# A change to a kernel

A Trainium2 kernel in raw Bass. Each change is traced through the code before it is run; then its result is given, and at the end why.

## The inputs

From the reference program:

~~~python
D_MODEL = 2048
BATCH = 1
SEQ = 512
DEPTH = 1
MEM_LEN = 256
A_HEADS = 6
A_HEAD_DIM = 128
A_KV_RANK = 256
IDX_HEADS = 16
IDX_DIM = 64
TOPK_MAX = 256
Q_BLOCK = 128
B_HEADS = 12
B_KV_HEADS = 2
B_HEAD_DIM = 64
WINDOW = 128
BAND_BLOCK = 128
C_HEADS = 4
C_HEAD_DIM = 128
NUM_BUCKETS = 32
MAX_DISTANCE = 128
EPS = 1e-6
A_WIDTH = A_HEADS * A_HEAD_DIM
B_WIDTH = B_HEADS * B_HEAD_DIM
B_KV_WIDTH = B_KV_HEADS * B_HEAD_DIM
C_WIDTH = C_HEADS * C_HEAD_DIM
N_BRANCH = 3
IN_SIZES = (A_WIDTH, A_KV_RANK, IDX_HEADS * IDX_DIM, IDX_DIM, IDX_HEADS, A_WIDTH,
            B_WIDTH, B_KV_WIDTH, B_KV_WIDTH, B_WIDTH,
            C_WIDTH, C_WIDTH,
            N_BRANCH * D_MODEL)
IN_COLS = sum(IN_SIZES)
HEAD_DIM = 64
MIX_WIDTH = D_MODEL
N_HEADS_A = (MIX_WIDTH // 2) // HEAD_DIM
N_HEADS_B = (MIX_WIDTH // 2) // HEAD_DIM
WIDTH_A = N_HEADS_A * HEAD_DIM
WIDTH_B = N_HEADS_B * HEAD_DIM
IN_WIDTH = 4 * WIDTH_A + 4 * WIDTH_B
T5_MAX_DISTANCE = 1024
GRID_W = 64
NA_ROWS = 8
def setup_inputs(seed=0):
    out = dict(first_inputs(seed))
    for name, value in second_inputs(seed + 1).items():
        if name != "x":
            out[name + "_2"] = value
    return out
def setup_inputs(seed=0):
    import zlib
    import numpy as np
    out = dict(_drawn_inputs(seed))
    spreads = {}
    factors = {'norm_g': 4.299,
     'kv_norm_g': 8.0,
     'idx_k_ln_g': 7.492,
     'idx_k_ln_b': 8.0,
     'q_norm_a': 8.0,
     'k_norm_a': 8.0,
     'q_norm_b': 8.0,
     'k_norm_b': 8.0,
     'sinks_b': 27.52,
     'mem_norm_g': 8.0,
     'q_norm_c': 8.0,
     'k_norm_c': 8.0,
     'gate_bias': 8.0,
     't5_bias_2': 7.757,
     'na_rpb_2': 6.154,
     'ln_bias_2': 2.842}
    for name, (base, spread) in spreads.items():
        noise = np.random.default_rng([zlib.crc32(name.encode()), seed]).standard_normal(out[name].shape)
        drawn = base * np.exp(spread * noise) if base else spread * noise
        out[name] = __import__('jax').numpy.asarray(drawn.astype(out[name].dtype))
    for name, factor in factors.items():
        out[name] = (out[name] * factor).astype(out[name].dtype)
    return out
~~~

## The kernel

This version passes the check below. Parts that the changes do not touch are left out, as marked.

~~~python
from contextlib import ExitStack
import numpy as np
import concourse.bass as bass
from concourse import mybir
F32 = mybir.dt.float32
F32R = mybir.dt.float32r
ACT = mybir.ActivationFunctionType
ALU = mybir.AluOpType
AX = mybir.AxisListType
P = 128
D, T, MEM = 2048, 512, 256
KT = D // P
TB = T // P
# ... lines 14 to 19 left out
ALPHA = 2.0 ** 0.25
# ... lines 21 to 28 left out
G_UP, G_WO, G_IN2, G_OUT2 = 52, 60, 68, 100
# ... lines 30 to 37 left out
CON = {}
# ... lines 39 to 43 left out
BLK_START = (0, 8, 24, 32)
# ... lines 45 to 94 left out
def build_kernel(nc, wst, xt_in, mem_in, par_in, con_in, pos_in, tab1_in, tab2_in, rpb_in, lng_in, lnb_in, out):
    out_v = out.rearrange("a (b p) d -> (a b) p d", p=P)
    iq_d = nc.dram_tensor("iq_d", [8, P, T], F32).ap()
    q_d = nc.dram_tensor("q_d", [16, P, T], F32).ap()
    k_d = nc.dram_tensor("k_d", [16, P, T], F32).ap()
    v_d = nc.dram_tensor("v_d", [16, P, T], F32).ap()
# ... lines 101 to 107 stand in the diff
    v2_d = nc.dram_tensor("v2_d", [T, P], F32)
    rows_a = nc.dram_tensor("rows_a", [HEADS_A, COPIES, ROW_A], F32)
    rows_b = nc.dram_tensor("rows_b", [ITEMS_B, COPIES, 2 * ROW_B], F32)
    rows_2d = nc.dram_tensor("rows_2d", [HEADS_2, COPIES, ROW_2], F32)
    rows_n = nc.dram_tensor("rows_n", [HEADS_2, COPIES, ROW_2], F32)
    ctx = ExitStack()
    with ctx:
# ... lines 115 to 119 left out
        def sb_at(name, shape, at, dt=F32):
            return nc.alloc_sbuf_tensor_at(name, shape, dt, offset=at)
        def sem(name):
            return ctx.enter_context(nc.semaphore(name))
        KB = 1024
        W_AT, RA, RB, Y = region(48 * KB), region(64 * KB), region(64 * KB), region(0)
# ... lines 126 to 129 left out
        act_b = [sb_at(f"act_b{i}", [P, KT, T], RB + 32 * KB * i, F32R) for i in range(2)]
# ... lines 131 to 190 left out
        w_hi_x = [sb_at("w_hi_x0", [P, CK * GC], RA + 48 * KB, F32R), sb_at("w_hi_x1", [P, CK * GC], Y, F32R)]
        w_lo_x = [sb_at("w_lo_x0", [P, CK * GC], RA + 56 * KB, F32R), sb_at("w_lo_x1", [P, CK * GC], Y + 8 * KB, F32R)]
        last_hi_w = [w_hi[0], w_hi_x[0], w_hi_x[1], w_hi[1]]
        last_lo_w = [w_lo[0], w_lo_x[0], w_lo_x[1], w_lo[1]]
        stage = [sb_at(f"stage{i}", [P, 2, T], Y + 4 * KB * i) for i in range(2)]
        prob = sb_at("prob", [P, 4, T], Y + 8 * KB)
        prob_t = [sb_at(f"prob_t{i}", [P, 4, P], Y + 16 * KB + 2 * KB * i) for i in range(2)]
        o_st = [sb_at(f"o_st{i}", [P, T], Y + 20 * KB + 2 * KB * i) for i in range(2)]
        prob_t1 = prob_t + [sb_at(f"prob_t1{i}", [P, 4, P], RB + (30, 62)[i] * KB) for i in range(2)]
        rbc = sb_at("rbc", [P, T], Y + 16 * KB)
        rdiag = sb_at("rdiag", [P, TB, P], Y + 18 * KB)
        tr_h = [sb_at(f"tr_h{i}", [P, T], Y + 20 * KB + 2 * KB * i) for i in range(2)]
        sq_q = sb_at("sq_q", [P, 2, T], Y + 8 * KB)
        ssq_rows = sb_at("ssq_rows", [P, 256], Y + 10 * KB)
        th_g = sb_at("th_g", [P, 2, T], Y + 12 * KB)
        mixg = sb_at("mixg", [P, 3, 2, T], Y)
# ... lines 207 to 212 stand in the diff
        con = sb_at("con", [P, N_CON], s0 + 512)
        s1 = s0 + 512 + 4 * N_CON + 64
        s1 = -(-s1 // 64) * 64
        small_at = [s1]
        def small(name, shape):
# ... lines 218 to 251 left out
        ident = con[:, CON["ident"][0]:CON["ident"][1]]
        ones = con[:, CON["ones"][0]:CON["ones"][1]]
        aident = con[:, CON["aident"][0]:CON["aident"][1]]
        bank = [ctx.enter_context(nc.psum_tensor(f"bank{i}", [P, 512], F32)) for i in range(8)]
        w_loaded = [sem(f"w_loaded{i}") for i in range(2)]
        wm_loaded = [sem(f"mem_w_loaded{i}") for i in range(2)]
        hi_ready, lo_ready = sem("hi_ready"), sem("lo_ready")
        chunk_used = sem("chunk_used")
        ev_act, ev_dve = sem("ev_act"), sem("ev_dve")
# ... lines 261 to 312 left out
        xr_loaded = [sem(f"xr_loaded{i}") for i in range(2)]
        x1f_s, x1h_s, x1l_s = sem("x1_ready"), sem("x1_and_keys2_hi"), sem("x1_and_queries2_lo")
        x1_out = [sem(f"x1_out{i}") for i in range(2)]
        st_s, x1_scaled = sem("stats_ready"), sem("x1_scaled")
        blk_done = sem("out_block_psum")
# ... lines 318 to 324 stand in the diff
            act.wait_ge(chunk_used, c - 3 if early else c - 1)
            act.activation(w_hi[s][:], w_raw[s][:], ACT.Copy).then_inc(hi_ready, 1)
        def split_lo(dve, c, s):
            dve.wait_ge(hi_ready, c + 1)
            dve.tensor_tensor(w_lo[s][:], w_raw[s][:], w_hi[s][:].bitcast(F32), ALU.subtract).then_inc(lo_ready, 1)
# ... lines 330 to 338 left out
        def rows_t(pe, s, kts, act, banks, first_k=0, last_k=KT - 1):
# ... lines 340 to 352 left out
        def group_rows(pe, g, act, blocks, width, banks, w=GC, between=None):
            for s in range(2):
# ... lines 355 to 357 left out
                last.then_inc(chunk_used, 1)
# ... lines 359 to 416 left out
        def _(sp):
# ... lines 418 to 425 left out
            def x_pair(m):
                sp.dma_start(x_raw[:, 2 * m:2 * m + 2, :], xt_in[2 * m:2 * m + 2].rearrange("n p t -> p n t")).then_inc(x_s[m], 16)
            def first_piece(c, kt):
                cols = slice(512 * kt, 512 * kt + 512)
# ... lines 430 to 494 left out
        def _(pe):
# ... lines 496 to 726 left out
            def qk(kind, it, k, q, kk):
                tb = tb_of(k)
                if kind == "B":
                    c0 = BAND0(k)
# ... lines 731 to 826 left out
            def wo_group(i, s, last_tiles=False):
                g = 2 * i + (G_WO + s)
                pe.wait_ge(x1f_s, 4 * i + (2 * s + 2))
                for c in range(2):
# ... lines 831 to 835 left out
                    rows_t(pe, c, range(6, 8), act_a, (2 * s, 2 * s + 1)).then_inc(chunk_used, 1)
# ... lines 837 to 879 left out
            pe.wait_ge(x1f_s, 18)
            pe.wait_ge(x1h_s, 9)
            pe.wait_ge(x1l_s, 7)
            def beat(kind, before, step, pair, par):
                if pair == 0:
                    pe.wait_ge(ev_dve, evac_dve(step - 1, 0))
                    pe.wait_ge(x1l_s, step + 8)
# ... lines 887 to 899 left out
            def pair_step(step, par, kind, before, gemm=True):
                for cc in range(4):
# ... lines 902 to 904 left out
                    if cc % 2 == 0 and before:
                        if kind == "A2" or (before == "A2" and cc == 0):
                            pe.wait_ge(ev_act, evac_act(step, cc // 2 - 1))
                            pe.wait_ge(ev_dve, evac_dve(step, cc // 2 - 1))
                        elif before == "M2":
                            pe.wait_ge(ev_act, evac_act(step - 1, cc // 2))
                            pe.wait_ge(ev_dve, evac_dve(step - 1, cc // 2))
                    elif cc == 2 and kind:
                        pe.wait_ge(ev_act, evac_act(step, 0))
                        pe.wait_ge(ev_dve, evac_dve(step, 0))
                    chunk_ready(pe, 2 * g + cc % 2)
                    rows_t(pe, cc % 2, range(6), act_b, in2_banks(kind, cc))
                    if cc == 1 and not kind:
                        pe.wait_ge(x1h_s, 10)
                        pe.wait_ge(x1l_s, 8)
                    rows_t(pe, cc % 2, range(6, 8), act_b, in2_banks(kind, cc)).then_inc(chunk_used, 1)
            pair_step(0, 1, None, None)
            pair_step(1, 0, "A2", None)
            with pe.Fori(0, 3) as i:
# ... lines 924 to 927 left out
            with pe.Fori(0, 3) as i:
                pair_step(2 * i + 10, 1, "M2", "M2")
                pair_step(2 * i + 11, 0, "M2", "M2")
            def y_split(pe, k):
                for n, (k0, k1) in enumerate(PARTS_2):
# ... lines 933 to 935 left out
            def out_products(n_out, s, c, kts, blocks):
                for kt in kts:
                    k = CK // 2 * c + kt
                    if n_out == 0:
                        y_split(pe, k)
                    for b in blocks:
# ... lines 942 to 948 stand in the diff
                if 0 in kts:
                    chunk_ready(pe, 2 * G_OUT2 + c)
                out_products(0, 0, c, kts, (0, 1))
            pe.wait_ge(x1l_s, 24)
            pe.wait_ge(ev_dve, evac_dve(15, 0))
# ... lines 954 to 958 left out
            pe.wait_ge(ev_act, evac_act(15, 1))
            pe.wait_ge(ev_dve, evac_dve(15, 1))
# ... lines 961 to 963 left out
            for cc in range(2, 4):
                pv2("M2", 15, cc, 0)
            early_products(1, range(4))
            pe.wait_ge(l2_ready, 128)
            def out_group(n_out, s):
# ... lines 969 to 1004 stand in the diff
                for c in range(4):
                    if b == 0:
                        chunk_ready(pe, 2 * G_OUT2 + 12 + c)
                    for kt in range(CK // 2):
                        k = CK // 2 * c + kt
                        for n, (l, r) in enumerate(((0, last_hi_w), (1, last_hi_w), (0, last_lo_w))):
                            last = pe.matmul(dst[:], act_b[l][:, k, b * P:(b + 1) * P], wt(r[c], kt, 0, 2 * GC, 2 * GC),
                                             start=False, stop=(k == KT - 1 and n == 2),
                                             skip_group_check=True)
                last.then_inc(blk_done, 1)
        @block.scalar
        def _(act):
            for first, n in ((e_ready, 8), (pt_act, 4), (i_rel, 6), (x1h_s, 2), (ev_act, 3)):
                act.sem_inc(first, n)
            def copy(dst, src, **kw):
                return act.activation(dst, src, ACT.Copy, **kw)
# ... lines 1021 to 1023 left out
            def mem_hi(m, halves=(0, 1)):
                act.wait_ge(mem_s[m], 16)
                for n in halves:
                    act.activation(mem_t[0][:, 2 * m + n, :], mem_raw[:, m, n * MEM:(n + 1) * MEM], ACT.Identity,
                                   scale=pcol("mem_g", 2 * m + n)).then_inc(mh_s, 1)
            def first_split_hi(c, kt):
                cols = slice(512 * kt, 512 * kt + 512)
# ... lines 1031 to 1034 left out
                copy(hi_m[c][:, cols], raw_m[c][:, cols]).then_inc(first_hi if kt < 3 else hi_ready, 1)
# ... lines 1036 to 1044 left out
            def mem_out(kv):
                act.wait_ge(chunk_used, 4 * kv + 4)
                act.wait_ge(rs_s, 2)
                dst = (mem_kn, mem_vn)[kv]
                act.activation(dst[:, 1, :], bank[2 * kv + 1][:], ACT.Identity, scale=rstd[:, 2:3]).then_inc(ev_act, 1)
            def mem_split_hi(c):
                act.wait_ge((wm_loaded if c % 4 >= 2 else w_loaded)[c % 2], 16 * (c // 4) + 16)
                if c >= 4:
                    act.wait_ge(chunk_used, c - 3)
                copy(hi_m[c % 4][:], raw_m[c % 4][:]).then_inc(hi_ready, 1)
            def tr_hi(i):
                act.wait_ge(th_s, i + 1)
                if i == KT // 2:
                    act.wait_ge(chunk_used, 8)
                copy(act_a[0][:, i, :], tr_h[i % 2][:]).then_inc(tt_s, 1)
# ... lines 1060 to 1094 left out
            copy(ik_hi_w[:], w_raw[1][:]).then_inc(hi_ready, 1)
# ... lines 1096 to 1098 left out
            def summed(g):
                act.wait_ge(chunk_used, 2 * g + 2)
# ... lines 1101 to 1103 left out
            act.wait_ge(chunk_used, C_X + 4)
# ... lines 1105 to 1110 left out
            last.then_inc(ev_act, 1)
            split_hi(act, 14, 0)
            act.wait_ge(cf_s, 1)
            copy(ckv_t[0][:], ckv_f[:]).then_inc(sp_h, 1)
            act.wait_ge(w_loaded[1], 16 * 6)
            act.wait_ge(chunk_used, 12)
            copy(w_hi[1][:], w_raw[1][:]).then_inc(hi_ready, 1)
            act.wait_ge(chunk_used, C_IK + 2)
            copy(ik_f[:], bank[2][0:80, :]).then_inc(ev_act, 1)
            def kv_out(kind):
                for b in range(TB):
# ... lines 1122 to 1124 left out
                    else:
                        act.wait_ge(chunk_used, C_KVUP + kind + 1)
                    copy((v_nat if kind else k_nat)[:, b, 384:768], bank[KV_BANK[u % 2] + 1][:, 0:384]).then_inc(kv_act, 1)
# ... lines 1128 to 1199 left out
            def exp(kind, it, k, sink=None):
                u = 4 * it + k
                act.wait_ge(m_ready, u + 1)
                if kind == "B":
                    for e in range(2):
                        c0 = 256 * e + BAND0(k)
# ... lines 1206 to 1230 left out
            def part_hi(parts, p, loads):
                k0, k1 = parts[p]
                act.wait_ge(ol_s[p], 16 * loads)
                copy(act_b[0][:, k0:k1, :], o_raw[:, k0:k1, :]).then_inc(oh_s, 1)
# ... lines 1235 to 1259 left out
            def up_hi_out(j):
                act.wait_ge(up_ch, 5 * j + 5)
                copy(act_a[0][:, bass.ds(2 * j, 2), :], m_acc[:], scale=0.5).then_inc(up_hi, 1)
# ... lines 1263 to 1267 left out
            with act.Fori(0, 4) as i:
                for s in range(2):
                    g = 2 * i + (G_WO + s)
                    hi2(g)
                    act.wait_ge(x1f_s, 4 * i + (2 * s + 6))
                    copy(act_b[0][:, bass.ds(4 * i + 2 * s, 2), :], stage[s][:]).then_inc(x1h_s, 1)
# ... lines 1274 to 1280 left out
            def last_hi(k, par):
                act.wait_ge(o2_ready, k + 1)
                copy(act_b[0][:, k, :], o_st[par][:]).then_inc(oh_s, 1)
            def y_hi(p):
                k0, k1 = PARTS_2[p]
                act.wait_ge(y_loaded[Y_LOADS.index(p)], 32)
                copy(act_b[0][:, k0:k1, :], o_raw[:, k0:k1, :]).then_inc(oh_s, 1)
            def pair_step(step, par, kind, before, new, final=False):
                for cc in range(4):
# ... lines 1290 to 1295 left out
                    if new:
                        if not kind:
                            split_hi(act, 2 * g + (cc % 2 + 1), 1 - cc % 2)
                        if cc == 1:
# ... lines 1300 to 1303 left out
                            copy(dst, src).then_inc(ev_act, 1)
                        elif cc == 3:
# ... lines 1306 to 1309 left out
                            if not (isinstance(step, int) and step == 0):
                                act.wait_ge(ev_dve, evac_dve(step - 1, 1))
                            act.activation(th_2[:, par, :], bank[in2_banks(kind, cc)[1]][:], ACT.Tanh, scale=0.5).then_inc(ev_act, 1)
# ... lines 1313 to 1319 left out
            with act.Fori(0, 2) as i:
# ... lines 1321 to 1324 left out
            split_hi(act, 2 * G_OUT2 + 1, 1)
# ... lines 1326 to 1330 left out
            split_hi(act, 2 * G_OUT2 + 2, 0)
            split_hi(act, 2 * G_OUT2 + 3, 1)
            last_hi(15, 1)
            act.drain().then_inc(barrier, 1)
            def last_split_hi(c):
                act.wait_ge(w_loaded[c % 2], 8 * (2 * G_OUT2 + c - c % 2) - 16)
                act.wait_ge(chunk_used, 2 * G_OUT2 + (12 if c == 15 else 11))
# ... lines 1338 to 1355 stand in the diff
                act.wait_ge(ln_e, b + 1)
                act.activation(ssk[:, b:b + 1], rsk[:, b:b + 1], ACT.Sqrt).then_inc(rt2_s, 1)
        @block.vector
        def _(dve):
            for first, n in ((l_ready, 8), (m_ready, 8), (p_ready, 8), (pt_dve, 4), (o_ready, 2), (i_acc, 6),
                             (up_ev, 3), (up_lo, 1), (x1f_s, 4), (ev_dve, 4)):
                dve.sem_inc(first, n)
            def scaled(dst, src, by):
                return dve.tensor_scalar(dst, src, by, None, ALU.mult)
            dve.wait_ge(par_s, 16)
            def mem_lo(m, halves=(0, 1)):
                for n in halves:
                    dve.wait_ge(mh_s, 2 * m + n + 1)
                    dve.scalar_tensor_tensor(out=mem_t[1][:, 2 * m + n, :], in0=mem_raw[:, m, n * MEM:(n + 1) * MEM],
                                             scalar=pcol("mem_g", 2 * m + n), in1=mem_t[0][:, 2 * m + n, :].bitcast(F32),
                                             op0=ALU.mult, op1=ALU.subtract).then_inc(ml_s, 1)
            def first_split_lo(c, kt):
                cols = slice(512 * kt, 512 * kt + 512)
                dve.wait_ge(first_hi if kt < 3 else hi_ready, 3 * c + kt + 1 if kt < 3 else c + 1)
                dve.tensor_tensor(lo_m[c][:, cols], raw_m[c][:, cols], hi_m[c][:, cols].bitcast(F32), ALU.subtract)\
                    .then_inc(first_lo if kt < 3 else lo_ready, 1)
            def mem_out(kv):
                dve.wait_ge(chunk_used, 4 * kv + 4)
                dve.wait_ge(rs_s, 2)
                scaled((mem_kn, mem_vn)[kv][:, 0, :], bank[2 * kv][:], rstd[:, 0:1]).then_inc(ev_dve, 1)
# ... lines 1381 to 1385 left out
            def tr_scale(i):
# ... lines 1387 to 1390 left out
                dve.scalar_tensor_tensor(out=tr_h[i % 2][:], in0=x_raw[:, i, :], scalar=pcol("norm_g", i),
                                         in1=rbc[:], op0=ALU.mult, op1=ALU.mult).then_inc(th_s, 1)
# ... lines 1393 to 1400 left out
            def mem_split_lo(c):
                dve.wait_ge(hi_ready, c + 1)
                dve.tensor_tensor(lo_m[c % 4][:], raw_m[c % 4][:], hi_m[c % 4][:].bitcast(F32), ALU.subtract).then_inc(lo_ready, 1)
# ... lines 1404 to 1409 left out
            dve.tensor_scalar(ssq[:, 0:4], bank[5][:, 0:4], 1.0 / D, EPS, ALU.mult, ALU.add).then_inc(rs_s, 1)
# ... lines 1411 to 1417 left out
            dve.tensor_scalar(ssk[:, 0:8], bank[5][:, 8:16], 1.0 / D, EPS, ALU.mult, ALU.add).then_inc(rs_s, 1)
# ... lines 1419 to 1428 left out
            for i in range(KT):
                if i + 1 < KT:
                    tr_scale(i + 1)
                if i == KT // 2:
                    dve.wait_ge(chunk_used, 8)
# ... lines 1434 to 1449 left out
            dve.tensor_tensor(ik_lo_w[:], w_raw[1][:], ik_hi_w[:].bitcast(F32), ALU.subtract).then_inc(lo_ready, 1)
# ... lines 1451 to 1455 left out
            def lo2(g):
                split_lo(dve, 2 * g + 1, 1)
                split_lo(dve, 2 * g + 2, 0)
            def summed(g):
                dve.wait_ge(chunk_used, 2 * g + 2)
            def means(width, count):
                dve.tensor_scalar(rsk[:, 0:width], ssk[:, 0:width], 1.0 / count, EPS, ALU.mult, ALU.add).then_inc(ms_s, 1)
# ... lines 1463 to 1504 left out
            def keys_out(blocks):
                for b in blocks:
                    dve.wait_ge(sp_t, 5 + b)
                    bk = 4 + 2 * (b % 2)
                    cols = slice(b * P, (b + 1) * P)
# ... lines 1510 to 1667 left out
            def soft_a(kind, it, k, rqc=None, par=0, nsink=None):
# ... lines 1669 to 1676 left out
                if kind == "B":
                    c0 = BAND0(k)
# ... lines 1679 to 1690 left out
                if kind == "A":
# ... lines 1692 to 1695 left out
                    dve.tensor_tensor_reduce(out=dst[:, 0:w], in0=dst[:, 0:w], in1=score[:, tb, 0:w], scale=1.0,
                                             scalar=-3.4e38, op0=ALU.add, op1=ALU.max, accum_out=mx[:, k, 0:1]).then_inc(l_ready, 1)
# ... lines 1698 to 1702 left out
            def soft_b(kind, it, k):
                u = 4 * it + k
                dve.wait_ge(e_ready, u + 1)
                if kind == "B":
                    dve.tensor_tensor(den[:, k, :], rs[:, k, :], es[:, k, :], ALU.add).then_inc(vb, 1)
# ... lines 1708 to 1735 left out
            def mix_item(kind, it0, i, par, last=False):
# ... lines 1737 to 1757 left out
                dve.scalar_tensor_tensor(out=o_st[par][:], in0=bank[O_BANK][:], scalar=0.5, in1=gb1[par][:],
                                         op0=ALU.mult, op1=ALU.mult).then_inc(o_ready, 1)
# ... lines 1760 to 1779 left out
            def part_lo(parts, p, before):
                k0, k1 = parts[p]
                dve.wait_ge(oh_s, before + p + 1)
                dve.tensor_tensor(act_b[1][:, k0:k1, :], o_raw[:, k0:k1, :], act_b[0][:, k0:k1, :].bitcast(F32),
                                  ALU.subtract).then_inc(olo_s, 1)
# ... lines 1785 to 1789 left out
            def up_out(j):
# ... lines 1791 to 1806 left out
                dve.tensor_tensor(m_acc[:], m_acc[:], m_tmp[:], ALU.add).then_inc(up_ch, 1)
                dve.wait_ge(up_ch, 5 * j + 1)
                summed(g)
                gated(2, m_tmp)
                dve.wait_ge(up_ev, 3 * j + 6)
                dve.tensor_tensor(m_acc[:], m_acc[:], m_tmp[:], ALU.add).then_inc(up_ch, 4)
                dve.wait_ge(up_hi, j + 1)
                dve.scalar_tensor_tensor(out=act_a[1][:, bass.ds(2 * j, 2), :].rearrange("p a b -> p (a b)"),
                                         in0=m_acc[:].rearrange("p a b -> p (a b)"), scalar=0.5,
                                         in1=act_a[0][:, bass.ds(2 * j, 2), :].rearrange("p a b -> p (a b)").bitcast(F32),
                                         op0=ALU.mult, op1=ALU.subtract).then_inc(up_lo, 1)
# ... lines 1818 to 1836 stand in the diff
                for e in range(2):
                    dst, src = prob[:, 2 * slot + e, :], logit_bank(kind, step, cc, e)
                    dve.wait_ge(s2_ready, 2 * u + (e + 1 if kind != "M2" else 4 if not off else 2))
                    dve.nop(nofuse=True)
                    if kind == "A2":
                        tb = tb_of(cc)
                        ins = dve.tensor_tensor_reduce(out=dst, in0=src[:], in1=b2[2 * par + e][:, 384 - P * tb:896 - P * tb],
                                                       scale=1.0, scalar=-3.4e38, op0=ALU.add, op1=ALU.max,
                                                       accum_out=mx[:, cc, e:e + 1])
                    else:
                        ins = dve.tensor_tensor_reduce(out=dst[:, off:off + 256], in0=src[:, off:off + 256],
                                                       in1=nb[2 * par + e][:, cc, :, :].rearrange("p a b -> p (a b)"),
                                                       scale=1.0, scalar=-3.4e38, op0=ALU.add, op1=ALU.max,
# ... lines 1850 to 1913 left out
            def pair_step(step, par, kind, before, new, final=False):
                for cc in range(4):
# ... lines 1916 to 1919 left out
                    if new:
                        if not kind:
                            split()
                        if cc == 1:
                            summed(g)
                            q_l, k_l = qk_lo(new, 1 - par)
# ... lines 1926 to 1932 stand in the diff
                                                     op0=ALU.mult, op1=ALU.subtract).then_inc(ev_dve, 1)
                            dve.wait_ge(ev_act, evac_act(step, 0))
                            dve.tensor_tensor(q_l[:], q_raw[new == "N2"][:], q_h[:].bitcast(F32), ALU.subtract)\
                                .then_inc(x1l_s, 1)
                        elif cc == 3:
                            if final:
                                part_lo(PARTS_2, 0, len(PARTS_1))
                            summed(g)
                            if not (isinstance(step, int) and step < 2):
                                dve.wait_ge(v2_stored, 64 * step - 64)
                                dve.nop(nofuse=True)
# ... lines 1944 to 1947 left out
                            dve.wait_ge(ev_act, evac_act(step, 1))
                            if kind == "M2":
                                dve.wait_ge(o2_ready, step - 1)
                            dve.scalar_tensor_tensor(out=qkvg[1 - par][3][:], in0=th_2[:, par, :], scalar=1.0,
                                                     in1=bank[in2_banks(kind, cc)[1]][:], op0=ALU.add,
                                                     op1=ALU.mult).then_inc(ev_dve, 1)
# ... lines 1954 to 1980 left out
            split_lo(dve, 2 * G_OUT2 + 2, 0)
            split_lo(dve, 2 * G_OUT2 + 3, 1)
# ... lines 1983 to 1985 left out
            def last_split_lo(c):
                dve.wait_ge(hi_ready, 2 * G_OUT2 + c + 1)
                dve.tensor_tensor(last_lo_w[c - 12][:], w_raw[c % 2][:], last_hi_w[c - 12][:].bitcast(F32),
                                  ALU.subtract).then_inc(lo_ready, 1)
            def rows_out(n_out):
                for c in range(1 if n_out else 4, 5):
                    if 4 * n_out + c < 13:
                        split_lo(dve, 2 * G_OUT2 + 4 * n_out + c, c % 2)
                if n_out == 2:
                    for c in range(13, 16):
# ... lines 1996 to 2006 stand in the diff
            for n_out in range(3):
                rows_out(n_out)
            dve.wait_ge(ln_loaded, 32)
            for b in range(TB):
                dve.wait_ge(blk_done, b + 1)
# ... lines 2012 to 2015 left out
                dve.tensor_scalar(rsk[:, b:b + 1], mv[:, b, 1:2], LN_EPS, None, ALU.add).then_inc(ln_e, 1)
                dve.scalar_tensor_tensor(out=z[:, b, 0:1536], in0=z[:, b, 0:1536], scalar=mv[:, b, 0:1],
                                         in1=ln_g[:, 0:1536], op0=ALU.subtract, op1=ALU.mult)
                dve.scalar_tensor_tensor(out=z[:, b, 1536:2048], in0=bank[4 + b][:], scalar=mv[:, b, 0:1],
                                         in1=ln_g[:, 1536:2048], op0=ALU.subtract, op1=ALU.mult).then_inc(ln_m, 1)
# ... lines 2021 to 2024 left out
                for c0, c1 in OUT_PIECES[b]:
                    dve.scalar_tensor_tensor(out=z[:, b, c0:c1], in0=z[:, b, c0:c1], scalar=rsk[:, b:b + 1],
                                             in1=ln_b[:, c0:c1], op0=ALU.mult, op1=ALU.add).then_inc(ln_v, 1)
        @block.gpsimd
        def _(pool):
            pool.memset(warm[:], 0.0).then_inc(warm_s, 1)
            pool.wait_ge(ev_act, 5)
            pool.wait_ge(ev_dve, 6)
# ... lines 2033 to 2039 left out
            pool.wait_ge(ev_dve, 7)
# ... lines 2041 to 2050 left out
            def iq_store(g):
                pool.wait_ge(ev_act, g)
                pool.wait_ge(ev_dve, g)
# ... lines 2054 to 2079 left out
            for dst, g0, n in ((q_d, G_Q, 8), (g_d, G_GATE, 8)):
                with pool.Fori(0, n // 2) as i:
                    for s in range(2):
                        g = 2 * i + (g0 + s)
                        pool.wait_ge(ev_act, g)
                        pool.wait_ge(ev_dve, g)
                        pool.nop(nofuse=True)
                        pool.dma_start(tiles(dst, 4 * i + 2 * s), stage[s][:]).then_inc(staged_out[s], 16)
            for s in range(2):
                pool.wait_ge(staged_out[s], 176)
            def mix_store(g, i, par, t0):
                pool.wait_ge(ev_act, g)
                pool.nop(nofuse=True)
                pool.dma_start(mix_d[2 * i + (t0 + par)], stage[par][:].rearrange("p n t -> p (n t)")).then_inc(staged_out[par], 16)
# ... lines 2094 to 2173 left out
            def load_gates(j):
                pool.dma_start(mixg[:].rearrange("p c n t -> p c (n t)"),
                               mix_d[bass.ds(3 * j, 3)].rearrange("c p t -> p c t")).then_inc(mg_loaded, 16)
            for s in range(2):
                pool.wait_ge(staged_out[s], 368)
            load_gates(0)
            with pool.Fori(1, 8) as j:
                pool.wait_ge(up_ev, 3 * j + 3)
# ... lines 2182 to 2198 stand in the diff
                    if kind == "A2":
                        pool.dma_start(b2[2 * par + e][:], shifted(rows_2d, h, 127, 896, 16)).then_inc(b2_loaded[par], 16)
                    else:
                        pool.dma_start(nl[e][:].rearrange("p a b -> p (a b)"),
                                       shifted(rows_n, h - HEADS_2, 7 * 64 + 15, T, 64)).then_inc(b2_loaded[par], 16)
            def window_bias(step, par):
                pool.wait_ge(b2_loaded[par], bias2_count(step, par))
                pool.nop(nofuse=True)
                for e in range(2):
                    for cb in range(4):
                        c0 = BLK_START[cb] - 16 * cb + 16
                        m = con[:, CON["nmask"][0] + 32 * cb:CON["nmask"][0] + 32 * cb + 32]
                        last = pool.tensor_tensor(nb[2 * par + e][:, cb, :, :], nl[e][:, :, c0:c0 + 32],
                                                  m.unsqueeze(1).to_broadcast([P, 8, 32]), ALU.add)
                    last.then_inc(nb_ready, 1)
            def v_to_tokens(kind, step, par):
                pool.wait_ge(ev_dve, evac_dve(step - 1, 1))
                if not (isinstance(step, int) and step == 1):
                    pool.wait_ge(v2_loaded, v2_loads("A2" if isinstance(step, int) and step == 9 else kind, step - 1))
# ... lines 2218 to 2227 left out
                else:
                    for cb, w, c0, c1, a in WINDOW_PIECES:
                        pool.dma_start(v_tok_n[par][4 * c0:4 * c1, cb, :, :].rearrange("p a b -> p (a b)"),
                                       bass.AP(v2_d, 2048 * a + 1024 * w, [[2048, c1 - c0], [256, 4], [1, 256]])).then_inc(v2_loaded, 16)
# ... lines 2232 to 2237 left out
            def flip_load(kind, step, cc):
# ... lines 2239 to 2242 left out
                elif kind == "N2":
                    pool.wait_ge(pv2_ready, pv2_done(8, 1) if isinstance(step, int) and step == 9 else pv2_done(step - 1, slot))
                pool.nop(nofuse=True)
                pool.dma_start(prob2_t[slot][:], bass.AP(flip_d[slot], 0, [[256, P], [32 * 1024, 4], [1, 256]])).then_inc(iq_loaded[slot], 16)
# ... lines 2247 to 2276 left out
            pool.wait_ge(chunk_used, 2 * G_IN2)
            pair_step(0, 1, None, None, "A2")
            pair_step(1, 0, "A2", None, "A2")
            with pool.Fori(0, 3) as i:
# ... lines 2281 to 2284 left out
            with pool.Fori(0, 3) as i:
                pair_step(2 * i + 10, 1, "N2", "N2", "N2")
                pair_step(2 * i + 11, 0, "N2", "N2", "N2")
            v_to_tokens("N2", 16, 1)
            for pair in range(2):
                flips_over("N2", 16, pair)
            pool.drain().then_inc(barrier, 1)
# ... lines 2292 to 2308 stand in the diff
def wide_chunks(w):
    n = w.shape[1] // 512
    return w.reshape(4, CK // 2, P, n, 512).transpose(3, 0, 2, 1, 4).reshape(4 * n, P, CK * GC)
def padded(w):
    return np.pad(w, ((0, 0), (0, 0), (0, CK * GC - w.shape[2])))
# ... lines 2314 to 2355 left out
~~~

## The check

Each version is built for the chip and then run in the instruction-level simulator with its race detector on. The run must end, and the outputs must be finite and agree with the reference within bounds. A version can fail by a data race, a semaphore race, a deadlock, NaN or inf, wrong values, a read of memory that it has not written, or a refusal by the build. The simulator fills memory that was never written with NaN and refuses most reads of bytes that still belong to an earlier tile.

## Change 1, to the kernel above

~~~diff
--- before.py
+++ after.py
@@ -101,7 +101,8 @@
     g_d = nc.dram_tensor("g_d", [16, P, T], F32).ap()
     o_d = nc.dram_tensor("o_d", [16, P, T], F32).ap()
     mix_d = nc.dram_tensor("mix_d", [24, P, 2 * T], F32).ap()
-    x1_d = nc.dram_tensor("x1_d", [8, P, 2, T], F32).ap()
+    x1_d = nc.dram_tensor("x1_d", [2, P, 2, T], F32).ap()
+    x1t_d = nc.dram_tensor("x1t_d", [T, 3 * T], F32)
     y_d = nc.dram_tensor("y_d", [16, P, T], F32).ap()
     first_d = nc.dram_tensor("first_d", [8, 16], F32).ap()
     flip_d = [nc.dram_tensor(f"flip_d{i}", [P, 4, 256], F32) for i in range(2)]
@@ -207,6 +208,8 @@
         m_acc = sb_at("m_acc", [P, 2, T], Y + 12 * KB)
         m_tmp = sb_at("m_tmp", [P, 2, T], Y + 16 * KB)
         xr = [sb_at(f"xr{i}", [P, 2, T], Y + 8 * KB + 4 * KB * i) for i in range(2)]
+        x1_flip = [sb_at(f"x1_flip{i}", [P, 2, T], Y + 16 * KB + 4 * KB * i) for i in range(2)]
+        xw_t = [sb_at(f"xw_t{i}", [P, TB, T], Y + 8 * KB + 8 * KB * i) for i in range(2)]
         xw = [sb_at(f"xw{i}", [P, 4, T], Y + 8 * KB + 8 * KB * i) for i in range(2)]
         s0 = Y + 24 * KB
         params = sb_at("params_sb", [P, N_PAR], s0)
@@ -318,7 +321,7 @@
         ln_loaded, ln_s, ln_e, ln_v = sem("ln_loaded"), sem("ln_chain"), sem("ln_variance"), sem("ln_done")
         ln_m = sem("ln_centred")
         fin_out = sem("fin_out")
-        EV_ACT_OUT, EV_DVE_OUT = 83, 59
+        EV_DVE_OUT = 59
         OUT_PIECES = [[(0, 2048)]] * 3 + [[(512 * n, 512 * n + 512) for n in range(4)]]
         def split_hi(act, c, s, early=False):
             act.wait_ge(w_loaded[s], 8 * (c - s) - 16)
@@ -942,7 +945,7 @@
                         for n, (l, r) in enumerate(((0, w_hi), (1, w_hi), (0, w_lo))):
                             last = pe.matmul(bank[4 * s + b][:], act_b[l][:, k, b * P:(b + 1) * P],
                                              wt(r[c % 2], kt, 0, 2 * GC, 2 * GC),
-                                             start=(k == 0 and n == 0 and n_out == 0), stop=(k == KT - 1 and n == 2),
+                                             start=(k == 0 and n == 0), stop=(k == KT - 1 and n == 2),
                                              skip_group_check=True)
                 return last
             def early_products(c, kts):
@@ -969,36 +972,22 @@
                 if n_out == 1:
                     pe.wait_ge(o2_ready, 16)
                 if n_out >= 2:
-                    pe.wait_ge(ev_act, EV_ACT_OUT + n_out - 1)
                     pe.wait_ge(ev_dve, EV_DVE_OUT + n_out - 1)
-                if n_out:
-                    pe.wait_ge(x1_scaled, n_out)
-                    for b in range(TB):
-                        for n in range(4):
-                            pe.matmul(bank[4 * s + b][:, n * P:(n + 1) * P], xw[s][:, n, b * P:(b + 1) * P], ident,
-                                      start=(n == 0), stop=False, is_transpose=True, skip_group_check=True)
                 for c in range(4):
                     if c == 2 and n_out == 0:
                         for cc in range(4):
                             pv2("M2", 16, cc, 1)
-                    if c == 3 and n_out == 0:
-                        pe.wait_ge(xr_loaded[s], 80)
-                        for b in range(TB):
-                            for n in range(4):
-                                pe.matmul(bank[4 * s + b][:, n * P:(n + 1) * P], xw[s][:, n, b * P:(b + 1) * P], aident,
-                                          start=False, stop=False, skip_group_check=True)
                     early = n_out == 0 and c < 2
                     if not early:
                         chunk_ready(pe, 2 * G_OUT2 + 4 * n_out + c)
                     out_products(n_out, s, c, range(CK // 2), range(2 if early else 0, TB)).then_inc(chunk_used, 1)
             for n_out in range(3):
                 out_group(n_out, n_out % 2)
-            pe.wait_ge(ev_act, EV_ACT_OUT + 2)
             pe.wait_ge(ev_dve, EV_DVE_OUT + 2)
             for b in range(TB):
                 dst = bank[4 + b]
                 if b == 0:
-                    pe.wait_ge(x1_scaled, 3)
+                    pe.wait_ge(x1_scaled, 1)
                 for n in range(4):
                     pe.matmul(dst[:, n * P:(n + 1) * P], xw[1][:, n, b * P:(b + 1) * P], ident,
                               start=(n == 0), stop=False, is_transpose=True, skip_group_check=True)
@@ -1338,18 +1327,14 @@
                 act.activation(last_hi_w[c - 12][:], w_raw[c % 2][:], ACT.Copy).then_inc(hi_ready, 1)
             def rows_out(n_out):
                 for c in range(1 if n_out else 3, 5):
-                    if c == 3:
-                        act.wait_ge(xr_loaded[(n_out + 1) % 2], 16 * ((n_out + 1) // 2) + 80)
-                        copy(xw[(n_out + 1) % 2][:], xw[(n_out + 1) % 2][:], scale=ALPHA).then_inc(x1_scaled, 1)
+                    if c == 4 and n_out == 2:
+                        act.wait_ge(xr_loaded[1], 96)
+                        copy(xw[1][:], xw[1][:], scale=ALPHA).then_inc(x1_scaled, 1)
                     if 4 * n_out + c < 13 and (n_out or c > 3):
                         split_hi(act, 2 * G_OUT2 + 4 * n_out + c, c % 2)
                 if n_out == 2:
                     for c in range(13, 16):
                         last_split_hi(c)
-                act.wait_ge(chunk_used, 2 * G_OUT2 + 4 * n_out + 4)
-                for b in range(2):
-                    last = copy(z[:, b, 512 * n_out:512 * n_out + 512], bank[4 * (n_out % 2) + b][:])
-                last.then_inc(ev_act, 1)
             for n_out in range(3):
                 rows_out(n_out)
             for b in range(TB):
@@ -1818,19 +1803,27 @@
             up_out(0)
             with dve.Fori(1, 8) as j:
                 up_out(j)
-            with dve.Fori(0, 4) as i:
+            def x1_out_of(i, s):
+                g = 2 * i + (G_WO + s)
+                lo2(g)
+                summed(g)
+                dve.wait_ge(x1h_s, 2 * i + (s + 1))
+                dve.wait_ge(xr_loaded[s], 16 * i + 16)
+                for n in range(2):
+                    dve.tensor_tensor(stage[s][:, n, :], bank[2 * s + n][:], xr[s][:, n, :], ALU.add).then_inc(x1f_s, 1)
+                if not (isinstance(i, int) and i == 3):
+                    dve.wait_ge(x1_out[s], 128 * i + 16)
+                    dve.wait_ge(x1f_s, 4 * i + (2 * s + 6))
+                    dve.nop(nofuse=True)
+                    dve.transpose(x1_flip[s][:], stage[s][:])
+                dve.wait_ge(x1h_s, 2 * i + (s + 3))
+                dve.tensor_tensor(act_b[1][:, bass.ds(4 * i + 2 * s, 2), :], stage[s][:],
+                                  act_b[0][:, bass.ds(4 * i + 2 * s, 2), :].bitcast(F32), ALU.subtract).then_inc(x1l_s, 1)
+            with dve.Fori(0, 3) as i:
                 for s in range(2):
-                    g = 2 * i + (G_WO + s)
-                    lo2(g)
-                    summed(g)
-                    dve.wait_ge(x1_out[s], 16 * i + 16)
-                    dve.wait_ge(x1h_s, 2 * i + (s + 1))
-                    dve.wait_ge(xr_loaded[s], 16 * i + 16)
-                    for n in range(2):
-                        dve.tensor_tensor(stage[s][:, n, :], bank[2 * s + n][:], xr[s][:, n, :], ALU.add).then_inc(x1f_s, 1)
-                    dve.wait_ge(x1h_s, 2 * i + (s + 3))
-                    dve.tensor_tensor(act_b[1][:, bass.ds(4 * i + 2 * s, 2), :], stage[s][:],
-                                      act_b[0][:, bass.ds(4 * i + 2 * s, 2), :].bitcast(F32), ALU.subtract).then_inc(x1l_s, 1)
+                    x1_out_of(i, s)
+            for s in range(2):
+                x1_out_of(3, s)
             def soft2_a(kind, step, cc, par):
                 u = unit_of(step, cc)
                 slot, off = at2(kind, cc)
@@ -1926,7 +1919,7 @@
                             q_h, k_h = qkvg[1 - par][0:2]
                             if new == "A2" and isinstance(step, int) and step == 0:
                                 for s in range(2):
-                                    dve.wait_ge(x1_out[s], 80)
+                                    dve.wait_ge(x1_out[s], 416)
                             dve.tensor_scalar(k_h[:], bank[1][:], HD2 ** -0.5, None, ALU.mult).then_inc(x1h_s, 1)
                             dve.wait_ge(x1h_s, step + 11)
                             dve.scalar_tensor_tensor(out=k_l[:], in0=bank[1][:], scalar=HD2 ** -0.5, in1=k_h[:].bitcast(F32),
@@ -1996,11 +1989,12 @@
                         last_split_lo(c)
                 dve.wait_ge(chunk_used, 2 * G_OUT2 + 4 * n_out + 4)
                 cols = slice(512 * n_out, 512 * n_out + 512)
-                for b in range(2, TB):
-                    last = dve.tensor_copy(z[:, b, cols], bank[4 * (n_out % 2) + b][:])
+                dve.wait_ge(xr_loaded[n_out % 2], 16 * (n_out // 2) + 80)
+                for b in range(TB):
+                    last = dve.scalar_tensor_tensor(out=z[:, b, cols], in0=xw_t[n_out % 2][:, b, :], scalar=ALPHA,
+                                                    in1=bank[4 * (n_out % 2) + b][:], op0=ALU.mult, op1=ALU.add)
                 last.then_inc(ev_dve, 1)
                 dve.wait_ge(ev_dve, EV_DVE_OUT + n_out + 1)
-                dve.wait_ge(ev_act, EV_ACT_OUT + n_out + 1)
                 for b in range(TB):
                     last = dve.bn_stats(st_z[:, b, 6 * n_out:6 * n_out + 6], z[:, b, cols])
                 last.then_inc(st_s, 1)
@@ -2182,17 +2176,26 @@
                 pool.nop(nofuse=True)
                 load_gates(j)
             pool.wait_ge(up_lo, 9)
-            with pool.Fori(0, 4) as i:
+            with pool.Fori(0, 3) as i:
                 for s in range(2):
                     pool.wait_ge(x1f_s, 4 * i + (2 * s + 2))
                     pool.nop(nofuse=True)
                     pool.dma_start(xr[s][:], xt_in[bass.ds(4 * i + 2 * s, 2)].rearrange("n p t -> p n t")).then_inc(xr_loaded[s], 16)
                 for s in range(2):
-                    pool.wait_ge(x1f_s, 4 * i + (2 * s + 6))
+                    pool.wait_ge(x1l_s, 2 * i + (s + 1))
                     pool.nop(nofuse=True)
-                    pool.dma_start(x1_d[2 * i + s], stage[s][:]).then_inc(x1_out[s], 16)
+                    for n in range(2):
+                        for q in range(4):
+                            pool.dma_start(bass.AP(x1t_d, 512 * i + (256 * s + 128 * n + 32 * q), [[3 * T, 32], [32 * 3 * T, 16], [1, 32]]),
+                                           x1_flip[s][32 * q:32 * q + 32, n, :].rearrange("p (j b) -> p j b", b=32)).then_inc(x1_out[s], 16)
             for s in range(2):
-                pool.wait_ge(x1_out[s], 80)
+                pool.wait_ge(x1f_s, 14 + 2 * s)
+                pool.dma_start(xr[s][:], xt_in[12 + 2 * s:14 + 2 * s].rearrange("n p t -> p n t")).then_inc(xr_loaded[s], 16)
+            for s in range(2):
+                pool.wait_ge(x1f_s, 18 + 2 * s)
+                pool.dma_start(x1_d[s], stage[s][:]).then_inc(x1_out[s], 16)
+            for s in range(2):
+                pool.wait_ge(x1_out[s], 416)
             def bias_load(kind, step, par):
                 for e in range(2):
                     h = 2 * step + (e - 2)
@@ -2292,17 +2295,16 @@
             for s in range(2):
                 pool.wait_ge(y_out[s], 128)
             pool.wait_ge(barrier, 3)
-            def load_x1(n_out, s):
-                pool.dma_start(xw[s][:].rearrange("p (a n) t -> p a n t", a=2),
-                               x1_d[2 * n_out:2 * n_out + 2].rearrange("a p n t -> p a n t")).then_inc(xr_loaded[s], 16)
-            load_x1(0, 0)
-            load_x1(1, 1)
+            def load_x1_t(n_out):
+                pool.dma_start(xw_t[n_out % 2][:], bass.AP(x1t_d, 512 * n_out, [[3 * T, P], [P * 3 * T, TB], [1, T]])).then_inc(xr_loaded[n_out % 2], 16)
+            load_x1_t(0)
+            load_x1_t(1)
             pool.dma_start(ln_g[:], lng_in.partition_broadcast(P)).then_inc(ln_loaded, 16)
             pool.dma_start(ln_b[:], lnb_in.partition_broadcast(P)).then_inc(ln_loaded, 16)
-            for n_out in range(2, 4):
-                pool.wait_ge(chunk_used, 2 * G_OUT2 + 4 * n_out - 4)
-                pool.nop(nofuse=True)
-                load_x1(n_out, n_out % 2)
+            pool.wait_ge(ev_dve, EV_DVE_OUT + 1)
+            load_x1_t(2)
+            pool.wait_ge(ev_dve, EV_DVE_OUT + 2)
+            pool.dma_start(xw[1][:].rearrange("p (a n) t -> p a n t", a=2), x1_d.rearrange("a p n t -> p a n t")).then_inc(xr_loaded[1], 16)
 def chunks_of(w):
     n = w.shape[1] // GC
     return w.reshape(2, CK, P, n, GC).transpose(3, 0, 2, 1, 4).reshape(2 * n, P, CK * GC)
~~~

### Trace

1. Hunks in order.
- `x1_d` shrinks to 2 slabs, and `x1t_d` [512, 1536] is new.
- `x1_flip` (Y+16..24 KB) and `xw_t` (Y+8..16, Y+16..24 KB) are new names on region Y.
- `EV_ACT_OUT` goes.
- `out_products` starts every bank at `k == 0 and n == 0`.
- `out_group` loses the ev_act waits, the transposes and the `aident` products; the tail waits `x1_scaled` 1.
- ACT loses its `z` copies and two of its three scalings.
- DVE gets `x1_out_of` with a transpose, and the `x1_out` wait becomes 416.
- DVE evacuates all four blocks with `xw_t * ALPHA + bank`.
- Pool stores flipped tiles with 8 DMAs per (i, s), then two untransposed slabs; it loads `x1t_d` three times and `x1_d` into `xw[1]`.

2. `x1t_d` layout. The DVE transposes 32x32 blocks, so `x1_flip[32q+a, n, 32j+b]` holds feature 32q+b of tile n at token 32j+a. The store's offset `512*i + 256*s + 128*n + 32*q` with `[3*T, 32], [32*3*T, 16], [1, 32]` puts it at row 32j+a, column base+b. First trip i=0, s=0 covers columns 0..255; i=1, s=0 starts at 512; i=2, s=1, n=1, q=3 ends at 1024+256+128+96+31 = 1535. The reload at 512*n_out reads token p+128b, which matches `z[:, b, cols]`. Every element read has been written.

3. `x1_out` counts. The old wait `16 * i + 16` at i=0 needs 16 beforehand, from a line left out; the old final 80 = 16 + 64 agrees. New total: 16 + 3*128 + 16 = 416. The wait `128 * i + 16` asks 16, 144, 272, each a full round of the same `s`, so no partial DMA count satisfies it.

4. Is `stage` safe now that its write precedes the `x1_out` wait? Its earlier stored contents went out before Pool's `staged_out` 368, and `mixg` was then loaded over those bytes and consumed by DVE. Within the loop ACT's copy is covered by `x1h_s >= 2i+s+1`: two initial counts, so i=1, s=0 asks 3, the copy of (0,0). At i=3 the slab store waits `x1f_s` 18+2s, where 4 + 14 = 18 and 4 + 16 = 20. These agree.

5. Does Pool store `x1_flip` too early? It waits `x1l_s >= 2i+s+1`, incremented by the subtract that follows the transpose on DVE, whose queue is strict FIFO. The transpose itself waits for both adds through `x1f_s` 4i+2s+6.

6. PSUM. With n=0, k=0 starting each full [128, 512] output, `first_mm` clears exactly that bank's bits before the group accumulates. Banks 0..3 are restarted at n_out=2 after `EV_DVE_OUT + 1`, the n_out=0 evacuation; banks 4..7 get the tail after `EV_DVE_OUT + 2`. Group 1 loses its `x1_scaled` wait, but `chunk_ready` for chunk 4 rests on a later ACT split. The evacuation has one PSUM input, which VectorE permits.

7. Could the late load hang? ACT in `rows_out(2)`, c=4 waits `xr_loaded[1]` 96; Pool issues that load after `EV_DVE_OUT + 2`, which needs group 1's `chunk_used` and chunks 4..7. ACT split those in earlier steps. PE's group 2 needs chunks 8..11, split before the wait. No cycle appears.

8. `xr_loaded` counts: four `xr` loads give 64 on each. Load 0 gives [0]=80, load 1 gives [1]=80, load 2 gives [0]=96, the slab load gives [1]=96. The waits 80, 80, 96 and ACT's 96 fit.

9. Who else uses Y+8..16 KB late? `w_lo_x1` sits at `Y + 8 * KB`, 8 x 256 x 4 = 8 KB, exactly `xw_t[0]`. `last_lo_w = [w_lo[0], w_lo_x[0], w_lo_x[1], w_lo[1]]`, so `last_split_lo(14)` writes index 2, these bytes. In the old kernel PE's transposes read `xw[0]` at the head of group 2, and ACT's `last_split_hi(14)` waits `chunk_used` 2*G_OUT2+11, after that read.

10. Now the reader is DVE, at the end of `rows_out(2)`. DVE's order at n_out=2: `split_lo` 9..12; `last_split_lo` 13, 14, 15; `wait_ge(chunk_used, ...)`; `wait_ge(xr_loaded[0], 96)`; then `in0=xw_t[0]`. The write of `w_lo_x1` therefore comes before both the wait for load 2 and the read of load 2's bytes.

11. Does anything order load 2's DMA write before that DVE write? Load 2 is issued after `EV_DVE_OUT + 1` and signals `xr_loaded[0]` only. DVE at chunk 14 waits `hi_ready`, set by ACT after `xr_loaded[1]` 96. That is the slab DMA issued later on Pool's queue. The Trainium skill's DMA page says that DMAs through the same engine are not ordered and only the completion semaphore orders landed data. So the slab's count proves nothing about load 2. The two writes of Y+8..16 KB are unordered.

12. On any schedule the bytes are also wrong for one user. If the DMA lands first, columns 1024..1535 of `z` get ALPHA times low weight parts; if it lands last, the tail's chunk 14 products, `last_lo_w[2]`, may read x1 instead. The other half, `xw_t[1]`, is safe: the slab load waits `EV_DVE_OUT + 2`, the n_out=1 read.

13. Ranking: the unordered pair, load 2's DMA against DVE's `w_lo_x1` write, is met before the wrong `z` reaches an output, so a data race is the expected failure. Should the detector take queue order as completion order, wrong values would follow instead.

Verdict before the run: it fails with a data race (chance of passing: 4 in 100).

### Result

The version failed with a data race.

~~~text
RaceCondition: Single-core race (core 0)
READ(xw_t0_185) without proper synchronization with prior op WRITE(w_lo_x1_161) which is DVE instruction #2005, but this READ is only synchronized with DVE instructions through #2004.
Prior Instruction I-14179 : DVE TensorTensor wait:S[hi_ready]>=215 out=[dt.float32r@w_lo_x1_161_set:[[2048, 128], [1, 2048]]] in=[dt.float32@w_raw0_49_set:[[2048, 128], [1, 2048]], dt.float32@w_hi_x1_159_set:[[2048, 128], [1, 2048]]] op=AluOpType.subtract  update:S[lo_ready]++1
Current Instruction I-14184 : DVE TensorScalarPtr wait:S[xr_loaded0]>=96 out=[dt.float32@z_155_set+1024:[[8192, 128], [1, 512]]] in=[dt.float32@xw_t0_185_set:[[2048, 128], [1, 512]], 1.189207115002721, dt.float32@bank0_set:[[512, 128], [1, 512]]] op0=AluOpType.mult reverse0=False op1=AluOpType.add reverse1=False apply_transpose=False is_tensor_scalar_addr=False is_scalar_tensor_tensor=True is_tensor_tensor_scan=False negate_second_output=False 
~~~

## Trying a fix

Steps 9 and 10 found this clash: `hi_ready` 215 is 200+14+1, `last_split_lo(14)`, DVE #2005; the `xw_t[0]` read is synchronized only through #2004. Splits 14 and 15 must follow the evacuation's `ev_dve` wait, keeping `lo_ready` in chunk order; that also closes step 11's pair.

~~~diff
--- before.py
+++ after.py
@@ -1986,6 +1986,5 @@
                         split_lo(dve, 2 * G_OUT2 + 4 * n_out + c, c % 2)
                 if n_out == 2:
-                    for c in range(13, 16):
-                        last_split_lo(c)
+                    last_split_lo(13)
                 dve.wait_ge(chunk_used, 2 * G_OUT2 + 4 * n_out + 4)
                 cols = slice(512 * n_out, 512 * n_out + 512)
@@ -1996,4 +1995,7 @@
                 last.then_inc(ev_dve, 1)
                 dve.wait_ge(ev_dve, EV_DVE_OUT + n_out + 1)
+                if n_out == 2:
+                    for c in range(14, 16):
+                        last_split_lo(c)
                 for b in range(TB):
                     last = dve.bn_stats(st_z[:, b, 6 * n_out:6 * n_out + 6], z[:, b, cols])
~~~

`xr_loaded[0]` 96 now orders load 2 before the read, and the `ev_dve` wait orders the read before `w_lo_x1` is written. The evacuation needs only group 2's chunks 8 to 11, so the later splits should form no cycle; only the tail needs them. Counts stay the same. The remaining risk is a fault hidden in the tail or wrong values from the transposed store, though step 2 supports its layout. Chance of passing: 86 in 100.

The patched version passed the check.

The run confirms the cure in the simulator; the patched version was not run on a chip. It gives up the low splits of chunks 14 and 15 ahead of group 2's evacuation. "must" is too strong, since a separate buffer would also serve. "now" is false: `xr_loaded[0]` 96 already preceded the read. "needs only" omits that wait and DVE's splits of 12 and 13.

## Why change 1 failed

The vector engine page says that queue order does not make a same-engine read-after-write safe. A wait on `lo_ready` alone would order the pair but not mend the values: if load 2 has landed, the split overwrites x1, so a chip would be harmed by the code's own order. Before the change, DVE's split followed ACT's through `hi_ready`, and so inherited ACT's wait for PE's read of `xw[0]`.

The trace in hindsight. The forecast was right, and steps 9 and 10 decided it. Step 13 rests the race on another pair, "load 2's DMA against DVE's `w_lo_x1` write"; the message names that write against DVE's later read.

Step 13 is also false in "wrong values would follow instead": the reported pair is two DVE instructions, so a race stands whatever is assumed about DMA order.

Step 12's "On any schedule" is too wide if load 2 is unordered, as step 11 takes it: a DMA landing after PE's chunk 14 products and before DVE's read would spoil neither user.

The message does not name the DMA pair of step 11. There "proves nothing" and "unordered" are too strong, since the DMA page also says that a DMA's semaphore increment lands only after every earlier write from that SDMA engine, and that all 16 engines post one for a DMA issued from Pool. In the patched version DVE waits for load 2's own count before chunk 14's split. Step 6 and the fix's "only the tail needs them" lean on the left-out body of `chunk_ready`.

To carry over. When a change moves the last reader of a buffer to another engine, list every name allocated over those bytes and check that the next writer there is ordered after the new read. Where both sit on one engine, no wait puts a writer that stands first in program order after the read.
